# A change to a kernel

A Trainium2 kernel in raw Bass. Each change is traced through the code before it is run; then its result is given, and at the end why.

## The inputs

From the reference program:

~~~python
D_MODEL = 1024
BATCH = 1
SEQ = 512
DEPTH = 1
DEC_BATCH = 8
DEC_SEQ = 1
PAST_LEN = 1024
PAGE_SIZE = 128
POOL_WIDTH = 256
POOL_WINDOWS = (2, 4, 8, 16)
POOL_GROUPS = len(POOL_WINDOWS)
POOL_GROUP_DIM = POOL_WIDTH // POOL_GROUPS
POOL_BUF = max(POOL_WINDOWS) - 1
ATTN_HEADS = 6
HEAD_DIM = 64
ATTN_WIDTH = ATTN_HEADS * HEAD_DIM
DILATED = ((128, 1), (512, 4), (2048, 16))
ATTN_REACH = max(w for w, _ in DILATED)
ATTN_BLOCK = 128
CONV_WIDTH = D_MODEL - POOL_WIDTH - ATTN_WIDTH
CONV_KERNEL = 31
CONV_BUF = CONV_KERNEL - 1
MIX_WIDTH = POOL_WIDTH + ATTN_WIDTH + CONV_WIDTH
IN_PROJ_WIDTH = POOL_WIDTH + 3 * ATTN_WIDTH + 2 * CONV_WIDTH
N_EXPERTS = 32
TOP_K = 4
D_EXPERT = D_MODEL
SWIGLU_ALPHA = 1.702
SWIGLU_LIMIT = 7.0
MOE_BLOCK = 128
DEEPNORM_ALPHA = (2 * DEPTH) ** 0.25
DEEPNORM_BETA = (8 * DEPTH) ** -0.25
LN_EPS = 1e-5
kernel_name = "hymba_pool_dilated_conformer_moe_step"
~~~

The reference program's inputs, by name, type and shape:

~~~text
x_prompt: float32 [1, 512, 1024]
x_sample: float32 [8, 1, 1024]
state_pool: float32 [1, 8, 15, 256]
state_conv: float32 [1, 8, 30, 384]
cache_attn_k: float32 [1, 8, 1024, 6, 64]
cache_attn_v: float32 [1, 8, 1024, 6, 64]
w_in: float32 [1, 1024, 2176]
pool_w: float32 [1, 4, 64, 64]
pool_scale: float32 [1, 256]
conv_w: float32 [1, 31, 384]
conv_b: float32 [1, 384]
conv_ln_g: float32 [1, 384]
conv_ln_b: float32 [1, 384]
w_o: float32 [1, 1024, 1024]
ln1_g: float32 [1, 1024]
ln1_b: float32 [1, 1024]
router_w: float32 [1, 1024, 32]
router_b: float32 [1, 32]
expert_w_in: float32 [1, 32, 1024, 2048]
expert_b_in: float32 [1, 32, 2048]
expert_w_out: float32 [1, 32, 1024, 1024]
expert_b_out: float32 [1, 32, 1024]
ln2_g: float32 [1, 1024]
ln2_b: float32 [1, 1024]
~~~

## The kernel

This version passes the check below. Parts that the changes do not touch are left out, as marked.

~~~python
import math
from contextlib import ExitStack
import numpy as np
import concourse.bass as bass
from concourse import mybir
F32 = mybir.dt.float32
BF16 = mybir.dt.bfloat16
F16 = mybir.dt.float16
I32 = mybir.dt.int32
U32 = mybir.dt.uint32
ALU = mybir.AluOpType
ACT = mybir.ActivationFunctionType
AX = mybir.AxisListType
P = 128
D = 1024
KT = D // P
SEQ = 512
NS = 8
R = SEQ + NS
HALF = R // 2
NT = SEQ // P
POOLW, ATTW, CONVW = 256, 384, 384
NH, HD = 6, 64
# ... lines 24 to 30 left out
NE, TOPK = 32, 4
FF = 1024
# ... lines 33 to 37 left out
FEW = P // 2
GS = 32
NQ = 4
QC = D // NQ
JG = 5
JR = JG * GS
MAXR = -(-R // GS)
MAXN = -(-R // JR)
MAXQ = JG * MAXN
MAXJ = NE + (TOPK * R - NE) // JR
NJT = MAXJ + 8
# ... lines 49 to 54 stand in the diff
    at, out = 0, {}
    for name, w in widths:
        out[name] = (at, at + w)
        at += w
    return out, at
CONST, NCONST = _columns([
    ("ident", P), ("tri", P), ("ones", P), ("mean", P), ("invw", 2), ("cnt", 2 * PBUF), ("wmask", 2 * PBUF),
    ("spread", NH * NS), ("headof", NH), ("sbias", 2 * P + 1), ("gather", NS),
    ("diag", NH * NS), ("quarter", 1), ("part", NT + 1), ("tile0", NT + 1), ("exp", NE),
    ("over", MAXN), ("job", 1), ("step", MAXR - 1), ("stride", MAXR - 1), ("id32", GS), ("tie", NE), ("tie1", 1), ("place", NE)])
CHAN, NCHAN = _columns([("taps", 3 * TAPS), ("cb", 3), ("cg", 3), ("cbeta", 3), ("ps", 2)])
# ... lines 66 to 76 left out
def constants():
    c = np.zeros((P, NCONST), np.float32)
    def put(name, a):
        lo, hi = CONST[name]
        a = np.asarray(a, np.float32)
        c[:a.shape[0], lo:hi] = a.reshape(a.shape[0], hi - lo)
# ... lines 83 to 85 left out
    put("ones", np.ones((P, P)))
# ... lines 87 to 101 left out
    put("part", np.tile(NQ * p[:, None], (1, NT + 1)))
# ... lines 103 to 108 left out
    put("stride", np.tile(1.0 - GS * NE * MAXQ + np.where(t % JG == 0, (NE - 1) * JG, 0), (P, 1)))
# ... lines 110 to 128 left out
NPART = 5
def attention_steps():
    steps = []
    for n in range(NSTEPS + 5):
# ... lines 133 to 136 left out
        steps += [f"part{c}" for c in range(2 * NT) if PART_AT[c] == n]
    return steps
STEPS = FIRST_STEPS + attention_steps() + [f"wo{i}" for i in range(NT)]
STEP = {name: i for i, name in enumerate(STEPS)}
def slots():
    at = {name: [("pair", i % 2)] for i, name in enumerate(FIRST_STEPS)}
# ... lines 143 to 163 left out
    def mark(self, ins):
        self.n += 1
        ins.then_inc(self.sem, 1)
        return self.n
    def wait(self, n=None):
        self.eng.wait_ge(self.sem, self.base + (self.n if n is None else n))
    def do(self, ins):
        self.mark(ins)
        self.wait()
def layer(nc, xT, x_prompt, x_sample, pool_prefix, conv_prefix, state_pool, state_conv, cache_k, cache_v,
          w_in, pool_w, chan, w_o, ln1_g, ln1_b, router_w, router_b, e_in, e_brow, e_out, e_bout,
          ln2_g, ln2_b, consts, lists0, pbias,
          y_prompt, y_sample, p_pool, p_conv, p_k, p_v, s_pool, s_conv, s_k, s_v):
    x1_dram = nc.dram_tensor("x1_rows", [R, D], F32).ap()
    acc_dram = nc.dram_tensor("acc_rows", [R, D], F32).ap()
    q_dram = nc.dram_tensor("sample_queries", [NS, ATTW], F32).ap()
    lists_dram = nc.dram_tensor("list_rows", [GS, NE * MAXQ, 2], F32).ap()
    with ExitStack() as outer:
# ... lines 182 to 188 left out
        brow = keep("brow", [P, NQ, 2, QC], BF16)
        drow = keep("drow", [P, D], BF16)
        jobs = keep("jobs", [1, 6, NJT], I32)
        count = keep("job_count", [1, 1], I32)
        def C(name, rows=P):
            lo, hi = CONST[name]
            return cst[0:rows, lo:hi]
# ... lines 196 to 203 left out
def first_block(nc, o):
    xT, x_prompt, x_sample, w_in, w_o, cache_k, cache_v, state_pool, state_conv = (
        o[k] for k in "xT x_prompt x_sample w_in w_o cache_k cache_v state_pool state_conv".split())
    ring, lists, lists_in, more_lists_in, jobs, count, brow, drow, C, load_unit = (
        o[k] for k in "ring lists lists_in more_lists_in jobs count brow drow C load_unit".split())
    x1_dram, acc_dram, lists_dram, q_dram = o["x1_dram"], o["acc_dram"], o["lists_dram"], o["q_dram"]
    flat = ring[:, :, :].rearrange("p c n -> p (c n)")
    win = flat[:, 0:KT * PROJ]
    ATTN_IN = POOLW + 3 * ATTW
    wtile = win.rearrange("p (t k n) -> p t k n", k=KT, n=P)
    def tiles_of(lo, hi):
        first = (lo - ATTN_IN) // P if lo >= ATTN_IN else (2 * CONVW + lo) // P
        return slice(first, first + (hi - lo) // P)
    pb = flat[:, 0:NH * SEQ].rearrange("p (h q) -> p h q", h=NH)
    sc0 = NH * SEQ
    sc = flat[:, sc0:sc0 + 2 * SEQ].rearrange("p (u q) -> p u q", u=2)
    pr = flat[:, sc0 + 2 * SEQ:sc0 + 5 * SEQ].rearrange("p (u q) -> p u q", u=3)
    pt0 = sc0 + 5 * SEQ
    assert pt0 <= KT * 2 * CONVW
    pt = flat[:, pt0:pt0 + 2 * NT * SEQ].rearrange("p (u j q) -> p u j q", u=2, j=NT)
    wo0 = pt0 + 2 * NT * SEQ
    hole = KT * PROJ
    def wo(k):
        at = hole if k == NPART - 1 else wo0 + (k if k < NPART - 1 else k - 1) * D
        return flat[:, at:at + D]
    kc0 = 6 * 4096 - NS * 2 * ATTW
    assert wo0 + (KT - 1) * D <= hole and hole + D <= kc0
    kc = flat[:, kc0:].rearrange("p (b t f) -> p b t f", b=NS, t=2)
    vc = kc
    with ExitStack() as ctx:
        def sb(name, shape, dt=F32):
            return ctx.enter_context(nc.sbuf_tensor(name, shape, dt))
        def bsem(name):
            return ctx.enter_context(nc.semaphore(name))
        xt = sb("xt", [P, KT, R])
        late = xt[:, :, :].rearrange("p k r -> p (k r)")
        l1g, l1b = late[:, 0:D], late[:, D:2 * D]
        x1t = late[:, 2 * D:4 * D].rearrange("p (u k r) -> p u k r", u=2, k=KT)
# ... lines 242 to 246 left out
        qkv = sb("qkv", [P, 6 * R + 2 * FF])
        qT = qkv[:, 0:3 * R].rearrange("p (i r) -> p i r", i=3)
        kT = qkv[:, 3 * R:6 * R].rearrange("p (i r) -> p i r", i=3)
        v = qkv[:, 6 * R:6 * R + (NT + 1) * ATTW].rearrange("p (i f) -> p i f", f=ATTW)
        btok = qkv[:, 6 * R:]
# ... lines 252 to 256 left out
        x1 = conv[:, 0:NT * D].rearrange("p (u n) -> p u n", u=NT)
        qb = flat[:, pt0:pt0 + NS * ATTW].rearrange("p (s f) -> p s f", s=NS)
        ktok = sb("ktok", [P, 2, ATTW])
        row8 = sb("row8", [NS, D])
        ksam, qsam = row8[:, 0:ATTW], row8[:, ATTW:2 * ATTW]
        x1t4 = late[:, 3 * D:3 * D + KT * NS].rearrange("p (k r) -> p k r", k=KT)
# ... lines 263 to 271 left out
        tab = late[:, 2 * D:2 * D + 12 * NE].rearrange("p (k e) -> p k e", e=NE)
        above = late[:, 3 * D:3 * D + NE * MAXN].rearrange("p (e t) -> p e t", t=MAXN)
        fields = late[:, 2 * D + 12 * NE:2 * D + 12 * NE + 9]
        more = late[:, 2 * D + 13 * NE:2 * D + 13 * NE + JG - 1]
        jf = late[0:1, 2 * D + 14 * NE:2 * D + 14 * NE + 3 * P].rearrange("p (k b) -> p k b", k=3)
        placed = late[0:NE, 2 * D + 26 * NE:2 * D + 28 * NE].rearrange("p (k e) -> p k e", e=NE)
        beats = late[0:NE, 2 * D + 28 * NE:2 * D + 29 * NE]
        own = late[0:NE, 2 * D + 29 * NE:2 * D + 29 * NE + 4]
        jw = late[0:1, 2 * D + 30 * NE:2 * D + 30 * NE + NWORD]
# ... lines 281 to 287 left out
        nsteps = NH * NT
        negm = sb("negm", [P, 4, nsteps])
# ... lines 290 to 295 left out
        oh2 = up[:, 0, 0:2 * TOPK * NE].rearrange("p (u k e) -> p u k e", u=2, k=TOPK)
        ranked = up[:, 1, P:P + TOPK * NE].rearrange("p (k e) -> p k e", k=TOPK)
        past = up[:, 0, 2 * TOPK * NE:2 * TOPK * NE + TOPK * (MAXR - 1)].rearrange("p (k t) -> p k t", t=MAXR - 1)
        chosen4 = sb("chosen4", [P, NT + 1, TOPK])
        pairs = sb("pairs", [P, NT + 1, TOPK, 2])
        rank4 = sb("rank4", [P, TOPK])
        wraps = sb("wraps", [P, TOPK])
        spot = sb("spot", [P, TOPK])
        spots = sb("spots", [P, NT + 1, TOPK], I32)
        memb = sb("memb", [P, NT + 1, NE], BF16)
        trib = sb("tri_bf16", [P, 2, P], BF16)
        def chn(name):
            lo, hi = CHAN[name]
            return chan[:, lo:hi]
# ... lines 310 to 318 left out
        ld = {k: bsem(f"ld_{k}") for k in
              "xt xt2 gate0 a0 gate1 a1 gate2 a2 k q v pool cst chan pw ppre cpre rw rb kc vc pb wo wo2 l1 xr xr4 brow bout qb"
# ... lines 321 to 343 left out
        qk_done = bsem("qk_done")
# ... lines 345 to 364 left out
        split = bsem("bias_split_steps")
        brow_ready = bsem("brow_ready")
        placed_in_lists = bsem("placed_in_lists")
        listed = bsem("listed")
# ... lines 369 to 380 left out
        def emptied(eng, name):
            for n, (_, nth) in enumerate(SLOTS[name]):
                eng.wait_ge(freed(name, n), nth + 1)
        def rows(i):
            return P if i < NT else NS
# ... lines 386 to 389 left out
        def _(sp):
            def proj_cols(name, lo, hi):
                sp.dma_start(wtile[:, tiles_of(lo, hi)], w_in[:, lo // P:hi // P]).then_inc(ld[name], 16)
# ... lines 393 to 405 left out
            for lo, hi, t, step in ((0, P, 0, 1), (0, 96, 1, 4), (96, P, 1, 16)):
                first = {1: PAST - P, 4: 512, 16: 0}[step]
                sp.dma_start(kc[lo:hi, :, t, :],
                             cache_k[:, first:first + step * (hi - lo):step, :].rearrange("b p f -> p b f")
# ... lines 410 to 421 left out
            sp.dma_start(qb, q_dram.unsqueeze(0).broadcast_to([P, NS, ATTW])).then_inc(ld["qb"], 16)
            sp.dma_start(flat[:, wo0:wo0 + (NPART - 1) * D].rearrange("p (k n) -> p k n", n=D), w_o[:, 0:NPART - 1]).then_inc(ld["wo"], 16)
            sp.dma_start(wo(NPART - 1), w_o[:, NPART - 1]).then_inc(ld["wo"], 16)
# ... lines 425 to 430 left out
            def store_k(i):
                emptied(sp, f"kt{i}")
                sp.dma_start(o["p_k"][0, 0, i * P:(i + 1) * P].rearrange("r h d -> r (h d)"), ktok[:, i % 2]
                             ).then_inc(k_stored[i % 2], 16)
            for i in range(NT):
                store_v(i)
                store_k(i)
                if i == 0:
                    sp.wait_ge(conv_out, 1)
                    sp.dma_start(x1, x_prompt[0].rearrange("(i p) n -> p i n", p=P)).then_inc(ld["xr"], 16)
# ... lines 441 to 462 stand in the diff
            for j in range(4):
                load_unit(sp, 0, j)
            stepped(sp, f"wo{NT - 1}")
            for j in range(4, 9):
                load_unit(sp, 0, j)
            sp.wait_ge(stored, 16 * (NT + 1 + 4))
            sp.wait_ge(copied, 48)
            sp.wait_ge(k_stored[1], 32)
            sp.wait_ge(listed, 16 * TOPK * (NT + 1))
            for c in (0, 2):
                sp.dma_start(lists[c * GS:(c + 1) * GS, 0:NE * JG], lists_dram[:, 0:NE * JG]).then_inc(lists_in, 16)
            for c in range(NQ):
                sp.dma_start(lists[c * GS:(c + 1) * GS, NE * JG:], lists_dram[:, NE * JG:]).then_inc(more_lists_in, 16)
        @block.gpsimd
        def _(gp):
            ch = Chain(gp, pool)
# ... lines 479 to 482 left out
            for part in range(3):
                gp.dma_start(btok[part * NE:(part + 1) * NE], o["e_brow"]).then_inc(ld["brow"], 16)
            gp.wait_ge(zeroed, 4)
            sp_ch = Chain(gp, split)
            sp_ch.do(nc.gpsimd.memset(brow[:, :, :, :], 0.0))
            gp.wait_ge(ld["brow"], 48)
            by_quarter = lambda lo, hi: btok[lo:hi].rearrange("p (a c n) -> p c a n", a=2, c=NQ)
            def keep_high(lo, hi):
                for c in range(NQ):
                    sp_ch.mark(nc.gpsimd.tensor_copy(brow[lo:hi, c], by_quarter(lo, hi)[:, c]))
                sp_ch.wait()
            def take_off(lo, hi):
                for c in range(NQ):
                    sp_ch.mark(nc.gpsimd.tensor_tensor(by_quarter(lo, hi)[:, c], by_quarter(lo, hi)[:, c],
                                                       brow[lo:hi, c], ALU.subtract))
                sp_ch.wait()
            keep_high(0, 3 * NE)
            for part in (1, 2):
                take_off(part * NE, (part + 1) * NE)
# ... lines 502 to 521 stand in the diff
                if nth == 1:
                    gp.wait_ge(copied, 48)
                for k in range(TOPK):
                    nc.gpsimd.indirect_dma_start(
                        out=lists_dram.rearrange("s q c -> (s q) c"),
                        out_offset=bass.IndirectOffsetOnAxis(ap=spots[0:rows(i), i, k:k + 1], axis=0),
                        in_=pairs[0:rows(i), i, k], in_offset=None,
                        bounds_check=GS * NE * MAXQ - 1, oob_is_err=False).then_inc(listed, 16)
            for n in range(nsteps):
                gp.wait_ge(s_recip, n + 1)
                w = (n % NT + 1) * P
                nc.gpsimd.tensor_scalar(pr[:, n % 3, 0:w], pr[:, n % 3, 0:w], negm[:, 3, n:n + 1], None, ALU.mult
# ... lines 534 to 539 stand in the diff
        def _(a):
            def small_load(name, dst, src):
                a.dma_start(dst, src).then_inc(ld[name], 16)
            a.wait_ge(ld["xt2"], 16)
            small_load("cst", o["cst"][:, :], o["consts"])
            a.dma_start(lists_dram, o["lists0"]).then_inc(copied, 16)
            small_load("ppre", ppre[:, :, :, :], o["pool_prefix"])
            small_load("cpre", cpre[:, :, :, :], o["conv_prefix"])
            small_load("pw", pw[:, :, :], o["pool_w"])
            small_load("rw", rw[:, :, :], o["router_w"])
            small_load("rb", rb[:, :], o["router_b"])
            a.dma_start(o["s_pool"][0, :, 0:PBUF - 1], state_pool[0, :, 1:PBUF]).then_inc(copied, 16)
            a.dma_start(o["s_conv"][0, :, 0:CBUF - 1], state_conv[0, :, 1:CBUF]).then_inc(copied, 16)
            def evac(name, dst, src, scale=1.0, func=ACT.Copy):
                stepped(a, name)
                nc.scalar.activation(dst, src, func, scale=scale).then_inc(freed(name), 1)
            for i in range(3):
                evac(f"gate{i}", halves(sig[:, i]), bank(f"gate{i}")[:, :, 0:HALF], func=ACT.Sigmoid)
            def evac_v(i):
                evac(f"v{i}", v[0:rows(i), i], bank(f"v{i}")[0:rows(i), 0, 0:ATTW])
# ... lines 560 to 566 left out
            nc.scalar.activation(st[0:PBUF + NS, 0:POOLW], bank("states")[0:PBUF + NS, 0, 0:POOLW], ACT.Copy
# ... lines 568 to 571 left out
            for i in range(3):
                evac(f"q{i}", halves(qT[:, i]), bank(f"q{i}")[:, :, 0:HALF], scale=HD ** -0.5)
            evac("pw0", halves(mix[:, 0]), bank("pw0")[:, :, 0:HALF], scale=chn("ps")[:, 0:1])
# ... lines 575 to 578 left out
            evac("pw1", halves(mix[:, 1]), bank("pw1")[:, :, 0:HALF], scale=chn("ps")[:, 1:2])
            evac("ks", ksam, bank("ks")[0:NS, 0, 0:ATTW])
            evac("qs", qsam, bank("qs")[0:NS, 0, 0:ATTW])
            for i in range(3):
                a.wait_ge(z_done, i + 1)
                nc.scalar.activation(sig[:, i], cy[:, i], ACT.Sigmoid, scale=chn("cg")[:, i:i + 1],
                                     bias=chn("cbeta")[:, i:i + 1]).then_inc(swish, 1)
# ... lines 586 to 590 left out
            def sample_softmax():
                a.wait_ge(s_neg, 1)
                nc.scalar.activation(s48[:, :], s48[:, :], ACT.Exp, bias=col48[:, 3:4], accum_out=col48[:, 4:5]
                                     ).then_inc(s_exp, 1)
            def keep_probs():
                stepped(a, "probs")
                nc.scalar.activation(ps48[:, :, :], bank("probs")[:, 0:2 * NH * NS].rearrange("p (t c) -> p t c", t=2),
                                     ACT.Copy).then_inc(act, 1)
                evac("probs", dnew[:, :, :], bank("probs")[0:NS, 256:256 + NH * NS].rearrange("p (h b) -> p h b", h=NH))
            def keep_sample_values():
                stepped(a, "sy")
                sy = bank("sy")[:, 0:3 * 2 * NS].rearrange("p (g b j) -> p g b j", g=3, j=2)
                nc.scalar.activation(mix[0:HD, 2:5, SEQ:R], sy[0:HD, :, :, 0], ACT.Copy).then_inc(act, 1)
                nc.scalar.activation(mix[HD:P, 2:5, SEQ:R], sy[HD:P, :, :, 1], ACT.Copy).then_inc(freed("sy"), 1)
            def ln1_root(i, nth):
                a.wait_ge(var_ready, nth)
                nc.scalar.activation(mv[0:rows(i), 3:4], mv[0:rows(i), 1:2], ACT.Sqrt).then_inc(rstd_ready, 1)
            def x1_store(i, nth):
                a.wait_ge(x1_ready, nth)
                src = x1[:, i] if i < NT else row8[:, :]
                a.dma_start(x1_dram[i * P:i * P + rows(i)], src).then_inc(x1_sent, 16)
                a.dma_start(acc_dram[i * P:i * P + rows(i)], src).then_inc(x1_sent, 16)
            def top_exps(i, nth):
                m = rows(i)
                a.wait_ge(top_neg, nth)
                nc.scalar.activation(tf[0:m, 4:8], top[0:m, 0:4], ACT.Exp, bias=tf[0:m, 8:9],
                                     accum_out=tf[0:m, 9:10]).then_inc(top_exp, 1)
            for n in range(nsteps + 4):
# ... lines 619 to 630 left out
                if n < nsteps:
# ... lines 632 to 635 left out
                    nc.scalar.activation(pr[:, n % 3, 0:w], sc[:, n % 2, 0:w], ACT.Exp,
                                         bias=negm[:, 1, n:n + 1], accum_out=negm[:, 2, n:n + 1]
# ... lines 638 to 640 left out
                if n >= 4:
# ... lines 642 to 651 left out
                    nc.scalar.activation(pt[:, h % 2, 0:i + 1, i * P:(i + 1) * P],
                                         bT[m % 2][:, 0:(i + 1) * P].rearrange("p (j q) -> p j q", q=P),
                                         ACT.Copy).then_inc(pt_done, 1)
# ... lines 655 to 661 left out
            for i in range(NT):
                if i + 2 < NT:
                    ln1_root(i + 2, i + 4)
                for q in range(2):
                    a.wait_ge(x1T_done, 2 * i + q + 1)
                    nc.scalar.activation(x1t[:, i % 2, 4 * q:4 * q + 4, :],
                                         bT[q][:, 0:4 * P].rearrange("p (k r) -> p k r", k=4), ACT.Copy
# ... lines 669 to 671 left out
            a.wait_ge(listed, 16 * TOPK * (NT + 1))
            for c in (1, 3):
                a.dma_start(lists[c * GS:(c + 1) * GS, 0:NE * JG], lists_dram[:, 0:NE * JG]).then_inc(lists_in, 16)
            a.wait_ge(x1_sent, 32 * (NT + 1))
        @block.tensor
        def _(pe):
            def begin(name):
                for n, (_, nth) in enumerate(SLOTS[name]):
# ... lines 680 to 741 left out
            def project_v(i):
                b = begin(f"v{i}")
                for k in range(KT):
                    mm = nc.tensor.matmul(b[0:rows(i), 0, 0:ATTW], xt[:, k, i * P:i * P + rows(i)],
# ... lines 746 to 793 left out
            def out_part(c):
                i, h = divmod(c, 2)
                b = begin(f"part{c}")
# ... lines 797 to 799 left out
                for k in range(NPART):
                    mm = nc.tensor.matmul(b[:, :], mix[:, WO_ORDER[k], i * P:(i + 1) * P], wo(k)[:, h * 512:(h + 1) * 512],
                                          start=k == 0, stop=k == NPART - 1)
                mm.then_inc(pe_step, 1)
            def out_rest(i, lo, hi):
                b = bank(f"wo{i}")
                for k in range(lo, hi):
                    for h in range(2):
                        mm = nc.tensor.matmul(b[:, h], mix[:, WO_ORDER[k], i * P:(i + 1) * P],
                                              wo(k)[:, h * 512:(h + 1) * 512], start=k == NPART, stop=k == KT - 1)
                if hi == KT:
                    mm.then_inc(pe_step, 1)
            def out_sample():
                b = begin("wo4")
                emptied(pe, "sy")
                pe.wait_ge(ld["wo2"], 16)
# ... lines 816 to 826 left out
            def router_logits(dst, xT_of, x_wait):
                nc.tensor.matmul(dst, C("ones", 1)[:, 0:dst.shape[0]], rb[:, :], start=True, stop=False)
# ... lines 829 to 843 left out
            def scores(n):
# ... lines 845 to 848 left out
                nc.tensor.matmul(bS[n % 2][:, 0:(i + 1) * P], qT[lo:lo + HD, h // 2, i * P:(i + 1) * P],
                                 kT[lo:lo + HD, h // 2, 0:(i + 1) * P], start=True, stop=True
                                 ).then_inc(qk_done, 1)
# ... lines 852 to 868 left out
            for n in range(nsteps + 5):
                if n < nsteps:
                    scores(n)
                if 3 <= n < nsteps + 3:
# ... lines 873 to 892 left out
                if n == REST_AT:
                    begin("wo0")
# ... lines 895 to 897 left out
                    out_rest(0, NPART, KT - 1)
# ... lines 899 to 926 left out
            out_rest(1, NPART, KT)
            begin("wo2")
            out_rest(2, NPART, KT)
            turn_rows1(0)
            begin("wo3")
            out_rest(3, NPART, KT)
# ... lines 933 to 938 left out
            for j in range(NT + 1):
                mm = nc.tensor.matmul(bS[0][:, (NT + 2) * NE:(NT + 3) * NE], trib[0:rows(j), 1], memb[0:rows(j), j],
                                      start=j == 0, stop=j == NT)
            for j in range(NT + 1):
                mm = nc.tensor.matmul(bS[0][0:NE, (NT + 3) * NE:(NT + 3) * NE + 1], memb[0:rows(j), j],
                                      trib[0:rows(j), 1, 0:1], start=j == 0, stop=j == NT)
            mm.then_inc(counted, 1)
            pe.wait_ge(placed_ready, 1)
            nc.tensor.matmul(bS[0][:, (NT + 4) * NE:(NT + 6) * NE], C("ones", NE),
# ... lines 948 to 955 left out
        def _(d):
# ... lines 957 to 964 left out
            def conv_taps(i, lo, hi):
                for t in range(lo, hi):
# ... lines 967 to 989 left out
            for i in range(3):
                ch.mark(V.tensor_tensor(pre[:, i], cpre[:, i], taps[:, i, 0:CBUF].unsqueeze(1).broadcast_to([P, NS, CBUF]),
# ... lines 992 to 1015 left out
            for i in range(2):
                ch.mark(V.scalar_tensor_tensor(scr2[:, i, PBUF:SEQ], scr2[:, i, PBUF:SEQ], C("invw")[:, i:i + 1],
                                               up[:, i, 2 * PBUF:PBUF + SEQ], ALU.mult, ALU.subtract))
            ch.mark(V.tensor_tensor(scr2[:, :, 0:PBUF], scr[:, :, 0:PBUF], up[:, :, PBUF:2 * PBUF], ALU.subtract))
# ... lines 1020 to 1022 left out
            for i in range(2):
                ch.mark(V.tensor_tensor(pre[:, i], ppre[:, i], wm[:, i].unsqueeze(1).broadcast_to([P, NS, PBUF]), ALU.mult))
# ... lines 1025 to 1027 left out
            for i in range(2):
                ins = V.scalar_tensor_tensor(scr2[:, i, SEQ:R], pool8[:, i], C("invw")[:, i:i + 1],
                                             up[:, i, PBUF + SEQ:], ALU.mult, ALU.subtract)
# ... lines 1031 to 1033 left out
            for i in range(3):
                ins = V.tensor_tensor(halves(cy[:, i]), halves(cy[:, i]), bank("mean")[:, :, 0:HALF], ALU.subtract)
# ... lines 1036 to 1039 left out
            def sample_scores(s):
# ... lines 1041 to 1043 left out
                ch.do(V.tensor_tensor(prod, kc[:, s], qb[:, s].unsqueeze(1).broadcast_to([P, 2, ATTW]), ALU.mult))
# ... lines 1045 to 1087 left out
            def moments1(i):
                m = rows(i)
                xr = x1[:, i] if i < NT else row8[:, :]
                for h in range(2):
                    ch.mark(V.bn_stats(bn[0:m, h], xr[:, h * 512:(h + 1) * 512]))
                ch.wait()
                ch.do(V.bn_aggr(mv[0:m, 0:2], bn[0:m].rearrange("p h s -> p (h s)")))
                V.tensor_scalar(mv[0:m, 1:2], mv[0:m, 1:2], EPS, None, ALU.add).then_inc(var_ready, 1)
            def normal1(i, nth):
                m = rows(i)
                xr = x1[:, i] if i < NT else row8[:, :]
                if nth == 1:
                    d.wait_ge(ld["l1"], 32)
                ch.do(V.scalar_tensor_tensor(xr, xr, mv[0:m, 0:1], l1g[0:m], ALU.subtract, ALU.mult))
                d.wait_ge(rstd_ready, nth)
                ch.do(V.reciprocal(mv[0:m, 2:3], mv[0:m, 3:4]))
                V.scalar_tensor_tensor(xr, xr, mv[0:m, 2:3], l1b[0:m], ALU.mult, ALU.add).then_inc(x1_ready, 1)
# ... lines 1105 to 1113 left out
            def part_sum(c):
                i, h = divmod(c, 2)
                stepped(d, f"part{c}")
# ... lines 1117 to 1119 left out
                V.scalar_tensor_tensor(xr, xr, ALPHA_N, bank(f"part{c}"), ALU.mult, ALU.add).then_inc(freed(f"part{c}"), 1)
            def rest_sum(i):
                stepped(d, f"wo{i}")
                emptied(d, f"part{2 * i}")
                emptied(d, f"part{2 * i + 1}")
# ... lines 1125 to 1131 left out
            def choose_experts(i, nth, logits):
                m = rows(i)
# ... lines 1134 to 1139 left out
                ch.do(V.tensor_tensor(oh4[0:m], C("exp", m).unsqueeze(1).broadcast_to([m, TOPK, NE]),
                                      chosen4[0:m, i].unsqueeze(2).broadcast_to([m, TOPK, NE]), ALU.is_equal))
# ... lines 1142 to 1144 left out
            def weigh(i, nth):
                m = rows(i)
# ... lines 1147 to 1149 left out
            def place_in_lists(i, nth, ranks):
                m = rows(i)
                d.wait_ge(m_ready, nth)
                V.tensor_tensor(ranked[0:m], oh2[0:m, nth % 2], ranks.unsqueeze(1).broadcast_to([m, TOPK, NE]), ALU.mult
# ... lines 1154 to 1156 left out
                ch.do(V.tensor_tensor(past[0:m], C("step", m).unsqueeze(1).broadcast_to([m, TOPK, MAXR - 1]),
                                      rank4[0:m].unsqueeze(2).broadcast_to([m, TOPK, MAXR - 1]), ALU.is_le))
                ch.mark(V.scalar_tensor_tensor(spot[0:m], rank4[0:m], float(NE * MAXN), chosen4[0:m, i], ALU.mult, ALU.add))
                ch.do(V.tensor_tensor(past[0:m], past[0:m], C("stride", m).unsqueeze(1).broadcast_to([m, TOPK, MAXR - 1]),
                                      ALU.mult))
                ch.do(V.tensor_reduce(wraps[0:m], past[0:m], AX.X, ALU.add))
                V.scalar_tensor_tensor(spots[0:m, i], spot[0:m], float(JG), wraps[0:m], ALU.mult, ALU.add
                                       ).then_inc(placed_in_lists, 1)
            ch.mark(V.tensor_tensor(pairs[:, :, :, 0], C("part").unsqueeze(2).broadcast_to([P, NT + 1, TOPK]),
                                    C("tile0").unsqueeze(2).broadcast_to([P, NT + 1, TOPK]), ALU.add))
            V.tensor_copy(trib[:, 0], C("tri")).then_inc(bf_ready, 1)
            V.tensor_copy(trib[:, 1], C("ones")).then_inc(bf_ready, 1)
# ... lines 1169 to 1175 left out
            for n in range(nsteps + 1):
# ... lines 1177 to 1179 left out
                if n < nsteps:
                    h, i = divmod(n, NT)
                    w = (i + 1) * P
                    d.wait_ge(qk_done, n + 1)
# ... lines 1184 to 1211 left out
            def job_table():
# ... lines 1213 to 1228 left out
                ch.do(V.tensor_tensor(above, row(COUNT).unsqueeze(2).broadcast_to([P, NE, MAXN]),
                                      C("over").unsqueeze(1).broadcast_to([P, NE, MAXN]), ALU.is_gt))
# ... lines 1231 to 1244 left out
                ch.mark(V.tensor_tensor(fields[:, 5:6], C("job"), fields[:, 4:5], ALU.subtract))
# ... lines 1246 to 1253 left out
                ch.do(V.tensor_scalar(more, C("step")[:, 0:JG - 1], fields[:, 5:6], None, ALU.is_lt))
# ... lines 1255 to 1297 left out
def moe_block(nc, o):
    ring, lists, lists_in, more_lists_in, brow, drow, jobs, count, C, sem, load_unit, unit_in = (
        o[k] for k in "ring lists lists_in more_lists_in brow drow jobs count C sem load_unit unit_in".split())
    x1_dram, acc_dram = o["x1_dram"], o["acc_dram"]
    x1_quarters = x1_dram.rearrange("r (c n) -> (r c) n", n=QC)
    acc_quarters = acc_dram.rearrange("r (c n) -> (r c) n", n=QC)
    with ExitStack() as ctx:
        def sb(name, shape, dt=F32):
            return ctx.enter_context(nc.sbuf_tensor(name, shape, dt))
        def bsem(name):
            return ctx.enter_context(nc.semaphore(name))
        xq = sb("xq", [P, 2, JG, QC])
        xgT = sb("xgT", [P, JG, KT, GS])
        hid = sb("hid", [P, JG, FT, GS])
        y = sb("y", [P, 2, JG, QC])
        gg = sb("gg", [P, JG, QC])
        uu = sb("uu", [P, JG, QC])
        ss = sb("ss", [P, JG, QC])
        chosen = sb("chosen", [P, GS], BF16)
        chosen_down = sb("chosen_down", [P, GS], BF16)
        idx4 = sb("idx4", [P, AHEAD, JG], I32)
        gate4 = sb("gate4", [P, AHEAD, JG])
        l2g = sb("l2g", [P, D])
        l2b = sb("l2b", [P, D])
        fin = sb("fin", [P, NT + 1, D])
        zeros = sb("zeros", [P, 1], BF16)
        bn2 = sb("bn2", [P, 2, 2, 6])
        mv2 = sb("mv2", [P, NT + 1, 5])
        pu = ctx.enter_context(nc.psum_tensor("pu", [P, JG, 2, QC], F32))
        rest = ctx.enter_context(nc.psum_tensor("rest", [P, 3, 512], F32))
        flat = rest[:, :, :].rearrange("p b n -> p (b n)")
        py = flat[:, 0:JG * QC].rearrange("p (j n) -> p j n", n=QC)
# ... lines 1330 to 1333 left out
        sig_done = bsem("sigmoid_done")
        h_ready = bsem("hidden_ready")
        hid_ready = bsem("hidden_turned")
        chosen_ready = bsem("chosen_ready")
        chosen_down_ready = bsem("chosen_down_ready")
        named = bsem("named")
        gathered = bsem("gathered")
        turned = bsem("rows_turned")
        y_done = bsem("y_done")
        y_free = bsem("y_free")
# ... lines 1344 to 1349 stand in the diff
        scaled2 = bsem("scaled2")
        shift2 = bsem("ln2_shift_ready")
        normed2 = bsem("ln2_normed")
# ... lines 1353 to 1358 stand in the diff
            return P if i < NT else NS
        def load_sums(eng, i):
            eng.dma_start(fin[0:rows(i), i], acc_dram[i * P:i * P + rows(i)]).then_inc(acc_in[i], 16)
        def job_count(eng):
            return eng.value_load(count[0:1, 0:1], min_val=NE, max_val=MAXJ)
        block = ctx.enter_context(nc.Block())
        @block.sync
        def _(sp):
            def expert_of(b):
                return sp.value_load(jobs[0:1, 3, bass.ds(b, 1)], min_val=0, max_val=NE - 1)
# ... lines 1369 to 1372 left out
            sp.dma_start(l2g[:, :], o["ln2_g"].partition_broadcast(P)).then_inc(ln2_in, 16)
            sp.dma_start(l2b[:, :], o["ln2_b"].partition_broadcast(P)).then_inc(ln2_in, 16)
            last = job_count(sp)
            with sp.Fori(1, MAXJ) as u:
                with sp.If(u + 1 < last):
                    e = expert_of(u + 1)
                    for k in range(KT):
                        sp.wait_ge(up_done, KT * u + k + 1)
                        load_unit(sp, e, k)
                with sp.Else():
                    sp.nop()
                with sp.If(u < last):
                    e = expert_of(u)
                    for q in range(FT // 2):
                        sp.wait_ge(down_done, FT // 2 * u + q + 1)
                        load_unit(sp, e, KT + q)
# ... lines 1389 to 1405 stand in the diff
                return gp.value_load(jobs[0:1, 4, b], min_val=1, max_val=JG * MAXJ)
            def each_group(groups, f, j=0):
                f(j)
                if j + 1 < JG:
                    with gp.If(groups > j + 1):
                        each_group(groups, f, j + 1)
            def gather(u, groups):
                def rows_of(j):
                    nc.gpsimd.indirect_dma_start(
                        out=xq[:, u % 2, j], out_offset=None, in_=x1_quarters,
                        in_offset=bass.IndirectOffsetOnAxis(ap=idx4[:, u % AHEAD, j:j + 1], axis=0),
                        bounds_check=NQ * R - 1, oob_is_err=False).then_inc(gathered, 16)
                each_group(groups, rows_of)
            def scatter(u, groups):
                def rows_of(j):
                    nc.gpsimd.indirect_dma_start(
                        out=acc_quarters, out_offset=bass.IndirectOffsetOnAxis(ap=idx4[:, u % AHEAD, j:j + 1], axis=0),
                        in_=y[:, u % 2, j], in_offset=None, compute_op=ALU.add,
                        bounds_check=NQ * R - 1, oob_is_err=False).then_inc(scattered, 16)
                each_group(groups, rows_of)
            gp.sem_inc(y_free, 3)
# ... lines 1427 to 1432 stand in the diff
                    gp.sem_inc(gathers, 1)
                if u >= 2:
                    gp.wait_ge(turned, u - 1)
                gather(u, size)
            size = size_of(slice(0, 1))
            gp.wait_ge(y_done, 3)
            scatter(0, size)
            last = job_count(gp)
            with gp.Fori(0, -(-MAXJ // AHEAD)) as t:
                def place(i):
                    u = AHEAD * t + i
                    with gp.If(u < last):
                        with gp.If(u + 3 < last):
                            done, size = before(bass.ds(u + 3, 1)), size_of(bass.ds(u + 3, 1))
                            gp.wait_ge(named, u + 4)
                            gp.wait_ge(gathered, 16 * done)
                            gp.wait_ge(turned, u + 2)
                            gp.sem_inc(gathers, 1)
                            gather(i + 3, size)
                        done, size = before(bass.ds(u, 1)), size_of(bass.ds(u, 1))
                        gp.wait_ge(scattered, 16 * done)
                        gp.sem_inc(y_free, 1)
                        gp.wait_ge(y_done, u + 3)
                        gp.sem_inc(gathers, 1)
                        scatter(i, size)
                        if i < AHEAD:
                            place(i + 1)
                place(1)
            done = before(bass.ds(last, 1))
# ... lines 1462 to 1470 stand in the diff
            def quarter(c):
                return slice(c * GS, (c + 1) * GS)
            def each_group(groups, f, j=0):
                if j + 1 < JG:
                    with pe.If(groups > j + 1):
                        each_group(groups, f, j + 1)
                return f(j)
            def up(groups, step):
                def bias(j):
                    for c in range(NQ):
                        nc.tensor.matmul(pu[quarter(c), j], chosen[:, :], brow[:, c],
                                         start=True, stop=False, skip_group_check=True)
                def unit(k, j):
                    w = ring[:, k].rearrange("p (a n) -> p a n", a=2)
                    for c in range(NQ):
                        mm = nc.tensor.matmul(pu[quarter(c), j], xgT[:, j, k], w[:, :, c * QC:(c + 1) * QC],
                                              start=False, stop=k == KT - 1, skip_group_check=True)
                    return mm
                each_group(groups, bias)
# ... lines 1490 to 1492 left out
            def down(groups, step):
                def unit(q, j):
                    w = ring[:, KT + q].rearrange("p (f n) -> p f n", f=2)
                    for f in range(2):
                        for c in range(NQ):
                            mm = nc.tensor.matmul(py[quarter(c), j], hid[:, j, 2 * q + f],
                                                  w[:, f, c * QC:(c + 1) * QC],
# ... lines 1500 to 1505 left out
                def bias(j):
                    for c in range(NQ):
                        nc.tensor.matmul(py[quarter(c), j], chosen_down[:, :], drow[:, c * QC:(c + 1) * QC],
                                         start=False, stop=False, skip_group_check=True)
                each_group(groups, bias)
# ... lines 1511 to 1534 left out
                        pe.nop()
        @block.scalar
        def _(a):
            def sigmoid(u):
                a.wait_ge(g_ready, u + 1)
                nc.scalar.activation(ss[:, :, :], gg[:, :, :], ACT.Sigmoid, scale=SW_ALPHA).then_inc(sig_done, 1)
            def results(u):
                a.wait_ge(y_free, u + 2)
                a.wait_ge(down_done, FT // 2 * u + FT)
                ring4 = gate4[:, :, :].rearrange("p q j -> p (q j)")
                for j in range(JG):
# ... lines 1546 to 1551 stand in the diff
            with a.Fori(1, MAXJ) as u:
                with a.If(u < last):
                    sigmoid(u)
                    results(u - 1)
# ... lines 1556 to 1575 stand in the diff
            ch = Chain(d, dve)
            def choose(e):
                V.tensor_copy(chosen[:, :], C("id32")[:, bass.ds(e, 1)].broadcast_to([P, GS])).then_inc(chosen_ready, 1)
            def name_rows(at, u, block):
                at_job = bass.ds(block * JG, JG)
                gate, idx = (t[:, bass.ds(u % AHEAD, 1)].rearrange("p o j -> p (o j)") for t in (gate4, idx4))
                at.mark(V.tensor_copy(gate, lists[:, at_job, 1]))
                V.tensor_scalar(idx, lists[:, at_job, 0], C("quarter"), None, ALU.add).then_inc(named, 1)
            def through(b):
                return d.value_load(jobs[0:1, 4, b], min_val=1, max_val=JG * MAXJ)
            def turn_rows(half, groups):
                d.wait_ge(gathered, 16 * groups)
                V.transpose(xgT[:, :, :, :].rearrange("p j k s -> p (j k s)"),
                            xq[:, half].rearrange("p j n -> p (j n)")).then_inc(turned, 1)
# ... lines 1590 to 1606 left out
            with d.Fori(0, MAXJ // 2) as t:
                for half in range(2):
                    u = 2 * t + half
                    with d.If(u < last):
# ... lines 1611 to 1626 left out
                        at.do(V.scalar_tensor_tensor(uu[:, :, :], uu[:, :, :], 1.0, gg[:, :, :], ALU.add, ALU.mult))
                        d.wait_ge(sig_done, u + 1)
                        V.tensor_tensor(uu[:, :, :], uu[:, :, :], ss[:, :, :], ALU.mult).then_inc(h_ready, 1)
                        d.wait_ge(h_ready, u + 1)
                        d.wait_ge(down_done, FT // 2 * u + FT // 2)
                        V.tensor_copy(chosen_down[:, :], C("id32")[:, bass.ds(here, 1)].broadcast_to([P, GS])
                                      ).then_inc(chosen_down_ready, 1)
                        V.transpose(hid[:, :, :, :].rearrange("p j f s -> p (j f s)"),
                                    uu[:, :, :].rearrange("p j n -> p (j n)")).then_inc(hid_ready, 1)
                        assert at.n == per_job, at.n
                    with d.Else():
# ... lines 1638 to 1668 stand in the diff
    g = {k: np.asarray(a) for k, a in inputs.items()}
    def tiles(a, n):
        return np.ascontiguousarray(np.swapaxes(a.reshape(n, P, *a.shape[1:]), 0, 1))
    x = np.concatenate([g["x_prompt"][0], g["x_sample"][:, 0]], 0)
    blocks = np.zeros((P, 2, P), np.float32)
    for i in range(2 * 2):
        lo = (i % 2) * HD
        blocks[lo:lo + HD, i // 2, lo:lo + HD] = g["pool_w"][0, i]
    per_channel = [tiles(g["conv_w"][0].T, 3).reshape(P, -1)] + [
        tiles(g[k][0], n) for k, n in (("conv_b", 3), ("conv_ln_g", 3), ("conv_ln_b", 3), ("pool_scale", 2))]
    return {
# ... lines 1680 to 1685 left out
        "w_in": tiles(g["w_in"][0], KT).reshape(P, KT, PROJ // P, P).swapaxes(1, 2), "pool_w": blocks, "chan": np.concatenate(per_channel, 1), "w_o": tiles(g["w_o"][0], KT)[:, list(WO_ORDER)],
        "ln1_g": g["ln1_g"][0], "ln1_b": g["ln1_b"][0],
# ... lines 1688 to 1690 left out
        "e_out": np.ascontiguousarray(np.transpose(g["expert_w_out"][0].reshape(NE, NQ, FT // 2, 2, GS, D),
                                                   (0, 2, 1, 4, 3, 5))).reshape(NE, FT // 2, P, 2 * D),
        "e_bout": g["expert_b_out"],
# ... lines 1694 to 1696 left out
def kernel(**inputs):
# ... lines 1698 to 1705 left out
    for i, shape in enumerate(_OUTS):
# ... lines 1707 to 1710 left out
~~~

## The check

Each version is built for the chip and then run in the instruction-level simulator with its race detector on. The run must end, and the outputs must be finite and agree with the reference within bounds. A version can fail by a data race, a semaphore race, a deadlock, NaN or inf, wrong values, a read of memory that it has not written, or a refusal by the build. The simulator fills memory that was never written with NaN and refuses most reads of bytes that still belong to an earlier tile. The race detector takes semaphore waits and drains, with what follows from them, as order. Queue order serves between TensorE's matmuls and transposes, except in the row-tile case below; on another engine it does not order a compute instruction's write after an earlier compute instruction's read, whatever the distance. It also counts as data races, when nothing orders them, two engines on one PSUM bank and 32-partition quadrant, reads included; two matmuls from different row tiles of one tiling mode into one bank and quadrant; and two Pool instructions in which different Q7 cores both read or both write the same 16 partitions, the cores being counted from each operand's start partition. A wait on an engine's compute instruction covers its earlier compute instructions. Most reads of SBUF or PSUM bytes last written under another tensor's name are refused, padding included.

## Change 1, to the kernel above

~~~diff
--- before.py
+++ after.py
@@ -49,6 +49,7 @@
 NWORD = -(-(MAXJ + 1) // 3)
 AHEAD = 6
 UNITS = 12
+LAST_TILES = (4, 0, 1, 2, 3)
 PAD0 = R + 4
 ORDER = (0, 30, 10, 9, 15, 11, 22, 1, 25, 21, 24, 7, 18, 5, 17, 14, 23, 2, 28, 19, 4, 16, 12, 26, 8, 20, 3, 27, 6, 29, 13, 31)
 def _columns(widths):
@@ -441,22 +442,25 @@
             emptied(sp, f"v{NT}")
             sp.dma_start(o["s_v"][0, :, 0].rearrange("b h d -> b (h d)"), v[0:NS, NT]).then_inc(stored, 16)
             stepped(sp, f"v{NT}")
-            sp.dma_start(flat[:, wo0 + (NPART - 1) * D:wo0 + (KT - 1) * D].rearrange("p (k n) -> p k n", n=D), w_o[:, NPART:]
-                         ).then_inc(ld["wo2"], 16)
-            sp.dma_start(l1g, o["ln1_g"].partition_broadcast(P)).then_inc(ld["l1"], 16)
-            sp.dma_start(l1b, o["ln1_b"].partition_broadcast(P)).then_inc(ld["l1"], 16)
             sp.wait_ge(scored, 1)
             for lo, hi, t, step in ((0, P, 0, 1), (0, 96, 1, 4), (96, P, 1, 16)):
                 first = {1: PAST - P, 4: 512, 16: 0}[step]
                 sp.dma_start(vc[lo:hi, :, t, :],
                              cache_v[:, first:first + step * (hi - lo):step, :].rearrange("b p f -> p b f")
                              ).then_inc(ld["vc"], 16)
+            sp.dma_start(flat[:, wo0 + (NPART - 1) * D:wo0 + (KT - 1) * D].rearrange("p (k n) -> p k n", n=D), w_o[:, NPART:]
+                         ).then_inc(ld["wo2"], 16)
+            sp.dma_start(l1g, o["ln1_g"].partition_broadcast(P)).then_inc(ld["l1"], 16)
+            sp.dma_start(l1b, o["ln1_b"].partition_broadcast(P)).then_inc(ld["l1"], 16)
             sp.wait_ge(sn_done, 1)
             sp.wait_ge(k_stored[0], 48)
             sp.dma_start(row8[:, :], x_sample[:, 0]).then_inc(ld["xr4"], 16)
             stepped(sp, "sy")
             for j in range(9, UNITS):
                 load_unit(sp, 0, j)
+            sp.wait_ge(qk_done, nsteps)
+            for part in range(3):
+                sp.dma_start(qkv[part * NE:(part + 1) * NE, 0:D], o["e_bout"][0]).then_inc(ld["bout"], 16)
             stepped(sp, "pv2")
             sp.wait_ge(exp_done, nsteps)
             sp.wait_ge(normed, nsteps)
@@ -502,20 +506,6 @@
                 keep_high(part * NE, (part + 1) * NE)
             take_off(2 * NE, 3 * NE)
             keep_high(2 * NE, 3 * NE)
-            for part in range(3):
-                gp.dma_start(btok[part * NE:(part + 1) * NE, 0:D], o["e_bout"][0]).then_inc(ld["bout"], 16)
-            sp_ch.do(nc.gpsimd.memset(drow[:, :], 0.0))
-            gp.wait_ge(ld["bout"], 48)
-            def keep_high_out(lo, hi):
-                sp_ch.do(nc.gpsimd.tensor_copy(drow[lo:hi], btok[lo:hi, 0:D]))
-            def take_off_out(lo, hi):
-                sp_ch.do(nc.gpsimd.tensor_tensor(btok[lo:hi, 0:D], btok[lo:hi, 0:D], drow[lo:hi], ALU.subtract))
-            keep_high_out(0, 3 * NE)
-            for part in (1, 2):
-                take_off_out(part * NE, (part + 1) * NE)
-                keep_high_out(part * NE, (part + 1) * NE)
-            take_off_out(2 * NE, 3 * NE)
-            keep_high_out(2 * NE, 3 * NE)
             gp.sem_inc(brow_ready, 1)
             def list_rows(i, nth):
                 gp.wait_ge(placed_in_lists, nth)
@@ -534,6 +524,19 @@
                                         ).then_inc(normed, 1)
                 if n == RANK4_AT + 2:
                     list_rows(NT, 1)
+            otok = qkv[:, 0:D]
+            gp.wait_ge(ld["bout"], 48)
+            def keep_high_out(lo, hi):
+                sp_ch.do(nc.gpsimd.tensor_copy(drow[lo:hi], otok[lo:hi]))
+            def take_off_out(lo, hi):
+                sp_ch.do(nc.gpsimd.tensor_tensor(otok[lo:hi], otok[lo:hi], drow[lo:hi], ALU.subtract))
+            sp_ch.do(nc.gpsimd.memset(drow[:, :], 0.0))
+            keep_high_out(0, 3 * NE)
+            for part in (1, 2):
+                take_off_out(part * NE, (part + 1) * NE)
+                keep_high_out(part * NE, (part + 1) * NE)
+            take_off_out(2 * NE, 3 * NE)
+            keep_high_out(2 * NE, 3 * NE)
             for i in range(NT):
                 list_rows(i, i + 2)
         @block.scalar
@@ -1344,6 +1347,7 @@
         scattered = bsem("scattered")
         gathers = bsem("gathers_begun")
         xq_zero = bsem("xq_zero")
+        xq_half_zero = bsem("xq_half_zero")
         ln2_in = bsem("ln2_in")
         sums_done = bsem("sums_done")
         acc_in = [bsem(f"acc_in{i}") for i in range(NT + 1)]
@@ -1353,6 +1357,7 @@
         var2 = bsem("ln2_var_ready")
         rstd2 = bsem("ln2_rstd_ready")
         y_ready = bsem("y_ready")
+        last_ready = bsem("last_tile_ready")
         y_out = bsem("y_out")
         dve = bsem("dve_chain2")
         def rows(i):
@@ -1389,17 +1394,18 @@
                 with sp.Else():
                     sp.nop()
             sp.wait_ge(sums_done, 1)
-            for i in (0, 2, 4):
+            for i in LAST_TILES:
                 load_sums(sp, i)
-            for i in range(NT + 1):
-                sp.wait_ge(y_ready, i + 1)
+            for n, i in enumerate(LAST_TILES):
+                if n < NT:
+                    sp.wait_ge(y_ready, n + 1)
+                else:
+                    sp.wait_ge(last_ready, 1)
                 dst = o["y_prompt"][0, i * P:(i + 1) * P] if i < NT else o["y_sample"][:, 0]
                 sp.dma_start(dst, fin[0:rows(i), i]).then_inc(y_out, 16)
             sp.wait_ge(y_out, 16 * (NT + 1))
         @block.gpsimd
         def _(gp):
-            nc.gpsimd.memset(xq[:, :, :, :], 0.0).then_inc(xq_zero, 1)
-            gp.wait_ge(xq_zero, 1)
             def size_of(b):
                 return gp.value_load(jobs[0:1, 5, b], min_val=0, max_val=JG)
             def before(b):
@@ -1427,6 +1433,11 @@
             for u in range(4):
                 size = size_of(slice(u, u + 1))
                 gp.wait_ge(named, u + 1)
+                if u == 0:
+                    gp.wait_ge(xq_zero, 1)
+                if u == 1:
+                    nc.gpsimd.memset(xq[:, 1], 0.0).then_inc(xq_half_zero, 1)
+                    gp.wait_ge(xq_half_zero, 1)
                 if u >= 1:
                     done = before(slice(u, u + 1))
                     gp.wait_ge(gathered, 16 * done)
@@ -1462,9 +1473,9 @@
             gp.wait_ge(gathered, 16 * done)
             gp.wait_ge(scattered, 16 * done)
             gp.sem_inc(sums_done, 1)
-            for i in range(NT + 1):
+            for n, i in enumerate(LAST_TILES[:-1]):
                 m = rows(i)
-                gp.wait_ge(scaled2, i + 1)
+                gp.wait_ge(scaled2, n + 1)
                 nc.gpsimd.tensor_tensor(fin[0:m, i], fin[0:m, i], l2b[0:m], ALU.add).then_inc(y_ready, 1)
         @block.tensor
         def _(pe):
@@ -1546,6 +1557,9 @@
                     ins = nc.scalar.activation(y[:, bass.ds(u % 2, 1), j].rearrange("p o n -> p (o n)"), py[:, j], ACT.Copy,
                                                scale=ring4[:, bass.ds((u % AHEAD) * JG + j, 1)])
                 ins.then_inc(y_done, 1)
+            nc.scalar.activation(xq[:, 0].rearrange("p j n -> p (j n)").rearrange("p (a n) -> p a n", n=P),
+                                 C("ones").unsqueeze(1).broadcast_to([P, JG * QC // P, P]), ACT.Copy, scale=0.0
+                                 ).then_inc(xq_zero, 1)
             a.sem_inc(y_done, 2)
             sigmoid(0)
             last = job_count(a)
@@ -1556,20 +1570,19 @@
                 with a.Else():
                     a.nop()
             results(last - 1)
-            def ln2_root(i):
-                a.wait_ge(var2, i + 1)
+            def ln2_root(n):
+                i = LAST_TILES[n]
+                a.wait_ge(var2, n + 1)
                 nc.scalar.activation(mv2[0:rows(i), i, 3:4], mv2[0:rows(i), i, 1:2], ACT.Sqrt).then_inc(rstd2, 1)
-            a.wait_ge(sums_done, 1)
-            for i in (1, 3):
-                load_sums(a, i)
-            for i in range(NT + 2):
-                if i <= NT:
-                    ln2_root(i)
-                if i >= 1:
-                    m = rows(i - 1)
-                    a.wait_ge(shift2, i)
-                    nc.scalar.activation(fin[0:m, i - 1], fin[0:m, i - 1], ACT.Identity, bias=mv2[0:m, i - 1, 4:5],
-                                         scale=mv2[0:m, i - 1, 2:3]).then_inc(normed2, 1)
+            for n in range(NT + 2):
+                if n <= NT:
+                    ln2_root(n)
+                if n >= 1:
+                    i = LAST_TILES[n - 1]
+                    m = rows(i)
+                    a.wait_ge(shift2, n)
+                    nc.scalar.activation(fin[0:m, i], fin[0:m, i], ACT.Identity, bias=mv2[0:m, i, 4:5],
+                                         scale=mv2[0:m, i, 2:3]).then_inc(normed2, 1)
         @block.vector
         def _(d):
             V = nc.vector
@@ -1638,31 +1651,37 @@
                         d.nop()
             fc = Chain(d, sem("ln2_chain"))
             d.wait_ge(ln2_in, 32)
-            def moments(i):
+            def moments(n):
+                i = LAST_TILES[n]
                 m = rows(i)
                 d.wait_ge(acc_in[i], 16)
                 for h in range(2):
-                    fc.mark(V.bn_stats(bn2[0:m, i % 2, h], fin[0:m, i, h * 512:(h + 1) * 512]))
+                    fc.mark(V.bn_stats(bn2[0:m, n % 2, h], fin[0:m, i, h * 512:(h + 1) * 512]))
                 fc.wait()
-                fc.do(V.bn_aggr(mv2[0:m, i, 0:2], bn2[0:m, i % 2].rearrange("p h s -> p (h s)")))
+                fc.do(V.bn_aggr(mv2[0:m, i, 0:2], bn2[0:m, n % 2].rearrange("p h s -> p (h s)")))
                 V.tensor_scalar(mv2[0:m, i, 1:2], mv2[0:m, i, 1:2], EPS / ALPHA_N ** 2, None, ALU.add).then_inc(var2, 1)
-            def shift(i):
+            def shift(n):
+                i = LAST_TILES[n]
                 m = rows(i)
-                d.wait_ge(rstd2, i + 1)
+                d.wait_ge(rstd2, n + 1)
                 fc.do(V.reciprocal(mv2[0:m, i, 2:3], mv2[0:m, i, 3:4]))
                 V.scalar_tensor_tensor(mv2[0:m, i, 4:5], mv2[0:m, i, 0:1], -1.0, mv2[0:m, i, 2:3], ALU.mult, ALU.mult
                                        ).then_inc(shift2, 1)
-            def scale(i):
+            def scale(n):
+                i = LAST_TILES[n]
                 m = rows(i)
-                d.wait_ge(normed2, i + 1)
+                d.wait_ge(normed2, n + 1)
                 V.tensor_tensor(fin[0:m, i], fin[0:m, i], l2g[0:m], ALU.mult).then_inc(scaled2, 1)
-            for i in range(NT + 3):
-                if i <= NT:
-                    moments(i)
-                if 1 <= i <= NT + 1:
-                    shift(i - 1)
-                if i >= 2:
-                    scale(i - 2)
+            for n in range(NT + 3):
+                if n <= NT:
+                    moments(n)
+                if 1 <= n <= NT + 1:
+                    shift(n - 1)
+                if n >= 2:
+                    scale(n - 2)
+            i = LAST_TILES[NT]
+            d.wait_ge(scaled2, NT + 1)
+            V.tensor_tensor(fin[0:rows(i), i], fin[0:rows(i), i], l2b[0:rows(i)], ALU.add).then_inc(last_ready, 1)
 _OUTS = [(1, SEQ, D), (NS, 1, D), (1, 1, PBUF, POOLW), (1, 1, CBUF, CONVW), (1, 1, SEQ, NH, HD), (1, 1, SEQ, NH, HD),
          (1, NS, PBUF, POOLW), (1, NS, CBUF, CONVW), (1, NS, 1, NH, HD), (1, NS, 1, NH, HD)]
 def lay_out(inputs):
~~~

### Trace

1. The diff in order.
 - New constant `LAST_TILES = (4, 0, 1, 2, 3)`.
 - SP, first block: the `wo2` and `l1` loads move behind `scored` and the `vc` loads. Three `bout` loads into `qkv[..., 0:D]` are added after `qk_done >= nsteps`.
 - Pool, first block: the `drow` split leaves the front, reads `otok = qkv[:, 0:D]`, and stands after the normalising loop.
 - MoE: new semaphores `xq_half_zero` and `last_ready`. SP loads and stores `fin` in the new order. Pool no longer clears all of `xq`, clears `xq[:, 1]` at u=1, and adds `l2b` for four tiles only.
 - ACT clears `xq[:, 0]`, loses its two `load_sums` and its `sums_done` wait, and runs LN2 in the new order.
 - DVE: LN2 is re-indexed by n, and a last `l2b` add is new.

2. SP order. Could the later `wo2` overwrite something or starve a reader? Its region `wo0 + 4*D .. wo0 + 7*D` is asserted to end at or before `hole`, and `hole + D <= kc0`, so it is disjoint from `vc`. It is still behind `stepped(sp, f"v{NT}")`, so the `l1g`/`l1b` aliases of `xt` keep that wait. `vc` keeps `scored` right before it. Starvation: PE uses `wo2` in `out_sample`, after `emptied(pe, "sy")`, and `sy` already needs values loaded after `scored`. The other use is `out_rest(0, NPART, KT - 1)` at `n == REST_AT`. A cycle would need `scored` to wait, through DVE, for PE work behind PE's wait on `ld["wo2"]`. The positions of `REST_AT` and of `scored` are left out, so no cycle is shown. It remains a small doubt.

3. `bout` destination. Do its bytes still serve attention? Columns 0..1023 of `qkv` lie in `qT` (0..1559): i=0 holds 0..519 and i=1 holds 520..1039. `kT` starts at 1560 and `v` at 3120. The printed readers are the score matmuls, each with `.then_inc(qk_done, 1)`, 24 in all. `sp.wait_ge(qk_done, nsteps)` is 24, so the reads have finished, and PE's need of `qT` puts the ACT evacuations before them. The sample queries go through bank `qs` into `row8`, then `q_dram` and `qb`. SP has passed `scored` and `sy` by then. The loads write partitions 0..95, under the name `qkv` that Pool reads. No hazard among the printed accesses.

4. Can the new SP wait block its own producer? Score 24 needs q, k and the score banks, so DVE, ACT and Pool must run their trips. The SP instructions behind the wait are `pv2`, `exp_done`, `normed`, then units 0..8. Units 0..8 are expert weights for the next block. `xr`, `xr4`, `wo`, `wo2`, `vc` and `l1` are all issued before the wait. It can be met.

5. Pool `drow`. The chain is `gp.wait_ge(ld["bout"], 48)`, memset of all 128 rows with `do`, then copies and subtractions, each `do`. Parts: 0..95 rounded; 32..95 less its rounding, twice over for 64..95. Every link waits on `split`, which covers different Q7 cores on the same partitions too. `ld["bout"]` gets 3 × 16 = 48. `brow_ready` now fires once the `brow` split is done. `btok` is no longer touched after that, so whoever overwrites that space as `v` has nothing left to meet. The printed reader of `drow` is `down` in the MoE block, behind the end of this block. The last four `list_rows` are later, and SP and ACT wait for `listed` at 16·4·5 = 320 as before. Does the Pool wait close a cycle? SP reaches `bout` before waiting for `normed`, and Pool has emitted all 24 `normed` before waiting for `bout`. It does not.

6. `xq[:, 0]`. Is every byte written before DVE transposes the whole half? ACT's destination is 5·256 = 1280 columns viewed as 10 × 128. The source is `ones`, 128 columns broadcast 10 times, both fp32 in SBUF; 1 × 0.0 = 0. Pool at u=0 waits `xq_zero >= 1` before gather 0, and DVE waits `gathered >= 16 * groups`, so ACT write → Pool wait → DMA → DVE holds. The activation is ACT's first printed work with no wait in front, and `through` has a minimum of 1, so there is always a gather behind it.

7. `xq[:, 1]`. At u=1 Pool runs the memset, waits `xq_half_zero >= 1`, waits `gathered >= 16 * done`, then gathers. Does the memset meet gather 0 or transpose 0? Those touch half 0 only. Does DVE read half 1 too early? Its `gathered` target for job 1 counts job 1's own DMAs, and `each_group` always issues j=0. These are issued after the memset was awaited. At u=2, half 0 is reused after `turned >= 1`; at u=3, half 1 after `turned >= 2`. The loop continues with `turned >= u + 2`. `gathers` and `named` keep their counts.

8. LN2 hand run.
 - n=0: tile 4, m=8; DVE waits `acc_in[4]`, raises `var2` to 1; ACT's root waits 1 and raises `rstd2` to 1; the shift waits 1; ACT normalises at its n=1 with `shift2 >= 1`; the scale waits `normed2 >= 1`; Pool waits `scaled2 >= 1`; SP waits `y_ready >= 1` and stores to `y_sample`.
 - n=2: tile 1, all targets 3.
 - n=4: tile 3, targets 5. ACT's loop ends at n=5 with `shift2 >= 5`, DVE's at n=6 with scale(4).

 `bn2` slot n%2 repeats two trips later, after `fc` awaited the aggregate. Tiles 4 and 0 would both have had slot 0 under i%2; n%2 gives 0 and 1.

9. Last tile. DVE waits `scaled2 >= 5`, adds `l2b` in place and raises `last_ready` to 1. Pool stops after four adds, so it never touches tile 3, and SP's fifth trip waits `last_ready`, not a fifth `y_ready`. DVE has `ln2_in >= 32`, so `l2b` has landed. `y_out` ends at 80.

10. ACT's lost `sums_done` wait: does ACT now touch `fin` or `acc` too soon? SP alone loads all five tiles after `sums_done`. ACT's first `mv2` read is behind `var2`, itself behind `acc_in`. This one closes. Buffers do not grow; two semaphores are new, and the total against the Trainium skill's 256 cannot be formed from the printed lines.

11. Weighing. No printed access is left unordered and every count closes. The riskiest new access is the `bout` DMA over live `qT` columns, closed by `sp.wait_ge(qk_done, nsteps)`. The residual doubts are where PE meets `wo2` relative to `scored`, and an unprinted user of `qkv[:, 0:D]`. The forecast is that the version runs to the end with right values.

Verdict before the run: it passes the check (chance of passing: 85 in 100).

### Result

The version failed with a data race.

~~~text
RaceCondition: Serialization hazard (Pool instruction with Q7 core 2 reading SBUF partitions 32-47 then Pool instruction with Q7 core 0 reading SBUF partitions 32-47): the earlier instruction completes at semaphore $193 >= 64 and engine Pool has only waited for $193 >= 0 when the current instruction issues; two Q7 cores both reading, or both writing, the same 16 SBUF partitions at the same time can corrupt data and hang the Pool engine (seen on trn2 hardware). Make the Pool engine wait for the earlier instruction's completion before it issues the current one.
Earlier instruction:
I-249 :  PL DMACopy out=[dt.float32@list_rows_set:[[2, 20480], [1, 2]]] in=[dt.float32@pairs_set+38:[[40, 8], [1, 2]], dt.int32@spots_set+19:[[20, 8], [1, 1]], R[Pool_val_20479_247]] queue=qPoolDynamic mode=Copy oob_is_err=False cce_op=AluOpType.bypass single_packet=False ant_dge_precooked=False  update:S[listed]+=16
Current instruction:
I-261 :  PL TensorTensor wait:S[bias_split_steps]>=31 out=[dt.float32@qkv_set+165376:[[5168, 32], [1, 1024]]] in=[dt.float32@qkv_set+165376:[[5168, 32], [1, 1024]], dt.bfloat16@drow_set+32768:[[1024, 32], [1, 1024]]] op=AluOpType.subtract  update:S[bias_split_steps]++1
~~~

## Trying a fix

The message pairs `I-249`, a DMA of `list_rows(NT, 1)` that completes at `$193 >= 64` on `listed`, with `I-261`, the first subtraction of `take_off_out`. Its operands start at partition 32, so core 0 reads 32-47, which the detector gives to core 2 in `I-249`. The wait `bias_split_steps >= 31` covers Pool's compute (29 `brow` steps, the memset, one copy), not a DMA's completion, so step 5 is wrong here. Moving the `drow` split behind `list_rows(NT, 1)` set this off. Before the first shifted operand, Pool must await that call's `TOPK` DMAs: 16 · 4 = 64. Placed there, the wait leaves the memset and first copy free; the later `list_rows` follow it. The other printed Pool compute behind indirect DMAs starts at partition 0.

~~~diff
--- before.py
+++ after.py
@@ -533,4 +533,5 @@
             sp_ch.do(nc.gpsimd.memset(drow[:, :], 0.0))
             keep_high_out(0, 3 * NE)
+            gp.wait_ge(listed, 16 * TOPK)
             for part in (1, 2):
                 take_off_out(part * NE, (part + 1) * NE)
~~~

Exactly four `listed` DMAs precede the wait, and the sixteen others are issued after it, so 64 means that all four have completed and no later increment can fill the count. They need only `placed_in_lists`, already met when they were issued, so no cycle arises. The shifted steps each await `split` before the next list DMA. What remains is a fault hidden behind this one, likely in left-out users of `qkv` or the `wo2` order. Chance of passing: 82 in 100.

The patched version passed the check.

The run confirms that awaiting 64 on `listed` closes the reported race and that nothing hidden stopped the check; the patched version was not run on a chip. It cures the fault, giving up the overlap of Pool's steps behind the wait with those DMAs. The shifted operands include those of the copies in `keep_high_out(part * NE, (part + 1) * NE)`, and the wait precedes these as well. "Only `placed_in_lists`" omits `gp.wait_ge(copied, 48)`, likewise already met.

## Why change 1 failed

The deciding rule comes from the check: two Pool instructions may not have different Q7 cores both read, or both write, the same 16 partitions unordered, and the cores are counted from each operand's start partition. Before the change the split ran ahead of every list DMA.

The hazard class is real on trn2. Whether this pair would harm a chip was not tried on one: the DMA's printed operands name eight rows from partition 0, although the detector counts a read of partitions 32-47 to it, and it was issued earlier in the loop.

The trace in hindsight. Step 5 went wrong: "Every link waits on `split`, which covers different Q7 cores on the same partitions too." It tested the split's links only against one another. The split's new neighbour, `list_rows(NT, 1)`, was left out of that test, and the list DMAs were considered only for their count on `listed`.

In the failing version the printed waits on `listed` stand on SP and ACT, none on Pool. The DMA's own `.then_inc(listed, 16)`, read beside the start partition in `take_off_out(part * NE, (part + 1) * NE)`, would have shown the gap.

Step 11's "No printed access is left unordered" inherits the error. Step 2's "The other use" is also incomplete: `out_rest(1, NPART, KT)` and its successors for tiles 2 and 3 read `wo2` as well. Step 4's list of the SP instructions behind the wait leaves out `stepped(sp, f"wo{NT - 1}")`, the waits after the units and the `lists` loads. Nothing follows from either omission.

To carry over. When Pool instructions get new neighbours, Pool-issued indirect DMAs included, compare the start partitions of their operands. Where different Q7 cores would both read, or both write, the same 16 partitions, the later instruction must be ordered after the completion of the earlier one. For a DMA that completion is counted on its own semaphore, as here on `listed`; waits on Pool's compute chain do not count for it.
